# A change to a kernel

A Trainium2 kernel in Tile. Each change is traced through the code before it is run; then its result is given, and at the end why.

## The inputs

From the reference program:

~~~python
D_MODEL = 1024
BATCH = 1
SEQ = 256
DEPTH = 2
DEC_BATCH = 1
DEC_SEQ = 1024
PAST_LEN = 512
GRID_W = 64
HEAD_DIM = 64
BRANCH_W = 512
A_HEADS = BRANCH_W // HEAD_DIM
A_KV_HEADS = 2
A_KV_W = A_KV_HEADS * HEAD_DIM
A_WINDOW = 128
A_BLOCK = 128
B_HEADS = BRANCH_W // HEAD_DIM
NB_ROWS = 8
NB_COLS = 16
NB_QCOLS = 16
NB_KCOLS = 32
LRU_WIDTH = BRANCH_W
LRU_BLOCKS = 8
LRU_BW = LRU_WIDTH // LRU_BLOCKS
LRU_C = 8.0
CONV_W = 4
N_BRANCH = 3
Q_BLOCK = 128
ROPE_BASE = 10000.0
EPS = 1e-6
NEG_INF = -1e30
IN_SPLITS = (BRANCH_W, A_KV_W, A_KV_W, BRANCH_W,
             BRANCH_W, BRANCH_W, BRANCH_W, BRANCH_W,
             LRU_WIDTH, LRU_WIDTH,
             D_MODEL, D_MODEL, D_MODEL)
IN_COLS = sum(IN_SPLITS)
IN_OFFSETS = tuple(int(v) for v in np.cumsum(IN_SPLITS)[:-1])
kernel_name = "hybrid_diffusion_prefix_trunk_step"
~~~

The reference program's inputs, by name, type and shape:

~~~text
x_prompt: float32 [1, 256, 1024]
x_sample: float32 [1, 1024, 1024]
cache_ka: float32 [1, 2, 512, 2, 64]
cache_va: float32 [1, 2, 512, 2, 64]
cache_kb: float32 [1, 2, 512, 8, 64]
cache_vb: float32 [1, 2, 512, 8, 64]
state_lru: float32 [1, 2, 2, 512]
c: float32 [1, 1024]
c_ctx: float32 [1024]
norm_g: float32 [2, 1024]
w_ada: float32 [2, 1024, 3072]
b_ada: float32 [2, 3072]
w_in: float32 [2, 1024, 7424]
a_q_norm: float32 [2, 64]
a_k_norm: float32 [2, 64]
a_sink: float32 [2, 8]
b_q_norm: float32 [2, 64]
b_k_norm: float32 [2, 64]
b_rpb: float32 [2, 8, 15, 31]
lru_conv_w: float32 [2, 4, 512]
lru_conv_b: float32 [2, 512]
lru_wa: float32 [2, 2, 8, 64, 64]
lru_ba: float32 [2, 2, 512]
lru_wx: float32 [2, 2, 8, 64, 64]
lru_bx: float32 [2, 2, 512]
lru_lambda: float32 [2, 2, 512]
w_branch: float32 [2, 3, 512, 1024]
w_out: float32 [2, 1024, 1024]
~~~

## The kernel

This version passes the check below. Parts that the changes do not touch are left out, as marked.

~~~python
import heapq
from collections import deque
import numpy as np
import concourse.bass as bass
import concourse.tile as tile
from concourse import mybir
F32 = mybir.dt.float32
F32R = mybir.dt.float32r
AF = mybir.ActivationFunctionType
ALU = mybir.AluOpType
AX = mybir.AxisListType
P = 128
D = 1024
KD = D // P
NLAT = 1024
NCTX = 256
NTOK = NLAT + NCTX
NPAST = 512
DEPTH = 2
GRID_W = 64
ROWS = NLAT // GRID_W
HD = 64
CHUNKS = ((0, 512), (512, 512), (1024, 256))
# ... lines 24 to 26 left out
O_AQ, O_AK, O_AV, O_AG = 0, 512, 640, 768
O_BQ, O_BK, O_BV, O_BG = 1280, 1792, 2304, 2816
O_CX, O_CG = 3328, 3840
O_GATE = 4352
R_NG, R_BADA, R_CW, R_CB, R_BA, R_BX, R_LAM, R_ST, R_QN = 0, 8, 32, 48, 52, 60, 68, 76, 84
# ... lines 32 to 68 left out
class Weave:
# ... lines 70 to 74 left out
        self.need = deque()
# ... lines 76 to 92 left out
    def when(self, *keys):
        def at():
            if any(k not in self.marks for k in keys):
                return None
            return max([self.marks[k] for k in keys], default=0.0)
        return at
    def loads(self, q):
        return next((fn for _, fn in q if hasattr(fn, "load")), None)
# ... lines 101 to 132 left out
    def run(self, chains=(), drain=False):
        chains = [[iter(c), 0.0] for c in chains]
        def at(c):
            return c[1]() if callable(c[1]) else c[1]
        while True:
# ... lines 138 to 148 left out
            if not chains and not self.need and self.open is None and not (drain and (self.spare or self.soon)):
# ... lines 150 to 152 left out
            if not chains and not self.need and self.open is None and not (drain and (self.spare or self.soon)):
# ... lines 154 to 158 left out
def trunk(nc, tc, ctx, I, K, O):
    PSUM = bass.MemoryType.PSUM
    DRAM = bass.MemoryType.DRAM
    W = Weave()
    def pool(name, **kw):
        return tc.tile_pool(name=name, bufs=1, reuse_waits="tile", **kw)
    cp = ctx.enter_context(pool("const"))
    wp = ctx.enter_context(pool("weights"))
    dp = ctx.enter_context(tc.tile_pool(name="dram", bufs=1, space=DRAM))
    pp = ctx.enter_context(tc.tile_pool(name="psum", bufs=1, space=PSUM))
    def ps_tile(tag, name):
        return pp.tile([P, 512], F32, tag=tag, name=name, bufs=PSB[tag])
    dma = nc.sync.dma_start
# ... lines 172 to 174 left out
    def f32(ap):
        return ap.bitcast(F32)
# ... lines 177 to 192 left out
    nc.scalar.dma_start(cst[:, :384], K["k_const"][:, :384])
    nc.scalar.dma_start(cst[:, 384:], K["k_const"][:, 768:])
# ... lines 195 to 201 left out
    x_d = [[dram(f"x_d{l}_{k}") for k in range(KD)] for l in range(DEPTH)]
    y_d = [[[dram(f"y_d{l}_{b}_{f}") for f in range(4)] for b in range(3)] for l in range(DEPTH)]
    g_d = [[[dram(f"g_d{l}_{b}_{f}") for f in range(KD)] for b in range(3)] for l in range(DEPTH)]
    s_d = [[[dram(f"s_d{l}_{b}_{f}") for f in range(4)] for b in range(3)] for l in range(DEPTH)]
    q_d = [[[dp.tile([HD, 2, 2, NTOK], F32, name=f"q_d{l}_{b}_{p}") for p in range(4)] for b in range(2)]
# ... lines 207 to 209 left out
    v_d = [[[dp.tile([P, NTOK // P, 2, 2, HD], F32, name=f"v_d{l}_{b}_{p}") for p in range(4 if b else 1)]
# ... lines 211 to 213 left out
    def columns(l, ap, q):
        rows = ap.tile([P, P], F32, tag="rows", name=f"rows{l}")
        for r0, n, src in ((R_NG, 8, I["norm_g"][l]), (R_BADA, 24, I["b_ada"][l]), (R_CB, 4, I["lru_conv_b"][l])):
            q(rows[r0:r0 + n], src.rearrange("(k p) -> k p", p=P))
        q(rows[R_CW:R_CW + 16], I["lru_conv_w"][l].rearrange("j (f p) -> (j f) p", p=P))
        for r0, src in ((R_BA, I["lru_ba"]), (R_BX, I["lru_bx"]), (R_LAM, I["lru_lambda"])):
            q(rows[r0:r0 + 8], src[l].rearrange("d (f p) -> (d f) p", p=P))
        q(rows[R_ST:R_ST + 8], I["state_lru"][0, l].rearrange("d (f p) -> (d f) p", p=P))
        for i, nm in enumerate(("a_q_norm", "a_k_norm", "b_q_norm", "b_k_norm")):
            for h in range(2):
                q(rows[R_QN + i:R_QN + i + 1, h * HD:(h + 1) * HD], I[nm][l:l + 1])
        sk = cp.tile([P, 2, 8], F32, name=f"sink{l}")
        q(sk[:, 0], I["a_sink"][l:l + 1].to_broadcast([P, 8]))
        sink.append(sk)
        crows.append(rows)
    def derived(l):
# ... lines 230 to 234 left out
        colT.append(ct)
        dc = cp.tile([P, 68], F32, name=f"dcol{l}")
        dcol.append(dc)
    def constants(l):
        sk, ct, dc = sink[l], colT[l], dcol[l]
        tc.keep_in_program_order(nc.vector.tensor_scalar(sk[:, 1], sk[:, 0], -1.0, None, ALU.mult))
        for i, c in enumerate((-HD ** -0.5, 1.0, -HD ** -0.5, 1.0)):
            nc.vector.tensor_scalar(dc[:, i:i + 1], ct[:, R_QN + i:R_QN + i + 1], -0.5 * c, None, ALU.mult)
        nc.vector.tensor_scalar(dc[:, 4:12], ct[:, R_BA:R_BA + 8], -1.0, None, ALU.mult)
        nc.vector.tensor_scalar(dc[:, 12:20], ct[:, R_BX:R_BX + 8], 0.5, None, ALU.mult)
# ... lines 245 to 247 left out
        nc.vector.tensor_scalar(mx, lam, -1.0, None, ALU.mult)
# ... lines 249 to 252 left out
        nc.vector.tensor_tensor(z, z, y, ALU.mult)
        nc.vector.tensor_tensor(z2, z, z, ALU.mult)
        nc.vector.tensor_scalar(acc, z2, 1.0 / 17, 1.0 / 15, ALU.mult, ALU.add)
        for n in (13, 11, 9, 7, 5, 3, 1):
            nc.vector.tensor_tensor(acc, acc, z2, ALU.mult)
            nc.vector.tensor_scalar(acc, acc, 1.0 / n, None, ALU.add)
        nc.vector.tensor_tensor(acc, acc, z, ALU.mult)
        nc.vector.tensor_scalar(mx, mx, 0.0, None, ALU.max)
        nc.vector.scalar_tensor_tensor(acc, acc, 2.0, mx, ALU.mult, ALU.add)
        nc.vector.tensor_scalar(dc[:, 20:28], acc, -8.0, None, ALU.mult)
        nc.vector.tensor_scalar(dc[:, 28:36], acc, 8.0, None, ALU.mult)
    mod = [cp.tile([P, 24, 2], F32, name=f"mod{l}") for l in range(DEPTH)]
    sl = cp.tile([P, 16], F32, name="sl")
    def silu_cond(ap):
        rows = ap.tile([16, P], F32, tag="crow", name="crow")
        nc.scalar.dma_start(rows[0:8], I["c"][0].rearrange("(k p) -> k p", p=P))
        nc.scalar.dma_start(rows[8:16], I["c_ctx"].rearrange("(k p) -> k p", p=P))
# ... lines 270 to 276 left out
        nc.vector.tensor_tensor(sl, sl, cc, ALU.mult)
    def cond_columns(ap):
        sT = ap.tile([P, KD, 32], F32, tag="sT", name="sT")
# ... lines 280 to 282 left out
    def ada_load(l, n, i, kk, ap, bufs, q=dma):
        w = ap.tile([P, kk, 512], F32, tag="wa", name=f"wa{l}_{n}_{i}", bufs=bufs)
        src = I["w_ada"][l, i * kk * P:(i + 1) * kk * P, n * 512:(n + 1) * 512]
        return w, q(w, src.rearrange("(k p) m -> p k m", p=P))
# ... lines 287 to 290 left out
    def ada_parts(l, n, ps, ap, copy):
        m4 = ap.tile([P, 512], F32, tag="m4", name=f"m4{l}_{n}", bufs=2)
        copy(m4, ps)
        return m4
    def ada_columns(l, n, m4, tag):
# ... lines 296 to 300 left out
        nc.vector.tensor_tensor(mod[l][:, 4 * n:4 * n + 4], pt[:, 0:8].rearrange("p (f i) -> p f i", i=2),
                                b.unsqueeze(2).to_broadcast([P, 4, 2]), ALU.add)
        for f in range(4 * n, 4 * n + 4):
            if 8 <= f < 16:
                k = f - 8
                nc.vector.tensor_scalar(dcol[l][:, 36 + 2 * k:38 + 2 * k], mod[l][:, f], 1.0,
                                        colT[l][:, R_NG + k:R_NG + k + 1], ALU.add, ALU.mult)
        if n >= 4:
            f = 4 * n
            nc.vector.tensor_scalar(dcol[l][:, 52 + 2 * (f - 16):60 + 2 * (f - 16)],
                                    mod[l][:, f:f + 4].rearrange("p f i -> p (f i)"), 0.5, None, ALU.mult)
    def ada_chunk(l, n, ap, sT):
        ps = ps_tile("o", f"ada{l}_{n}")
        ahead = []
        for i in range(KD + T["aa"]):
            if i < KD:
                ahead.append(ada_load(l, n, i, 1, ap, T["ab"], nc.gpsimd.dma_start)[0])
# ... lines 318 to 323 left out
    def ada_chain(chunks, ap):
        yield W.now + 15000
        sT = cond_columns(ap) if chunks else None
        for l, n in chunks:
# ... lines 328 to 334 left out
    def load_w(w, c0, name):
        parts = []
        for k0 in range(0, w.shape[0] // P, 4):
            r = wp.tile([P, 4, P], F32, tag="wr", name=f"{name}_r{k0}", bufs=2)
            ordered(dma(r, w[k0 * P:(k0 + 4) * P, c0:c0 + P].rearrange("(k p) m -> p k m", p=P)))
            parts += split_w(r, f"{name}_{k0}")
        return parts
    def split_w(r, name, wp=wp):
        hi = wp.tile([P, 4, P], F32R, tag="wh", name=f"{name}_h", bufs=4)
        lo = wp.tile([P, 4, P], F32R, tag="wl", name=f"{name}_l", bufs=4)
        nc.scalar.copy(hi, r)
        nc.gpsimd.tensor_sub(lo, r, f32(hi))
        return [(hi[:, k], lo[:, k]) for k in range(4)]
    def split(hi, lo, x):
        nc.scalar.copy(hi, x)
        nc.vector.tensor_sub(lo, x, f32(hi))
# ... lines 351 to 358 left out
    def job(w, c0, chunks, rhs, evac, name, before=None, tall=False):
        Wt = []
        def load():
            if not Wt:
                Wt.extend(load_w(w, c0, f"w{name}"))
        def run():
            if before is not None:
                before()
            if tall:
                ps = [ps_tile(W.next_bank(), f"{name}_{ci}")[:, :CHUNKS[ci][1]] for ci in chunks]
                for k in zip(*[product(p, Wt, rhs(ci)) for p, ci in zip(ps, chunks)]):
                    yield
                for p, ci in zip(ps, chunks):
                    evac(ci, p)
                yield
                return
            for ci in chunks:
                N = CHUNKS[ci][1]
                ps = ps_tile(W.next_bank(), f"{name}_{ci}")
                yield from product(ps[:, :N], Wt, rhs(ci))
                evac(ci, ps[:, :N])
# ... lines 380 to 385 stand in the diff
    class Hidden:
        def __init__(self, hp, l):
            self.hp, self.l = hp, l
            self.lat = [self.pair(k, "l", NLAT) for k in range(KD)]
            self.ctx = [None] * KD
        def pair(self, k, part, N):
            return tuple(self.hp.tile([P, N], F32R, name=f"h{i}{part}{self.l}_{k}", tag=f"h{i}{part}{k}") for i in "hl")
        def before(self, i, k, name):
            return self.hp.tile([P, NCTX], F32, name=name, tag=f"h{i}c{k}")
        def at(self, k, ci):
            c0, N = CHUNKS[ci]
            if c0 < NLAT:
                return tuple(t[:, c0:c0 + N] for t in self.lat[k])
# ... lines 399 to 412 stand in the diff
        for k0 in (0, 4):
            Wt = []
            for c, _, name in blocks:
                r = sp.tile([P, 4, P], F32, tag="ww", name=f"w{name}_r{k0}", bufs=4)
                ordered(dma(r, w[k0 * P:(k0 + 4) * P, c:c + P].rearrange("(k p) m -> p k m", p=P)))
                Wt.append(split_w(r, f"w{name}_{k0}", sp if k0 else wp))
                yield
            for k in range(4):
                xh, xl = H.at(k0 + k, ci)
                for p, Wj in zip(ps, Wt):
# ... lines 423 to 425 left out
                    mm(p[:, :N], wl, xh, False, k0 + k == KD - 1)
                if k < 3:
                    yield
            if k0:
                for p, (_, evac, _) in zip(ps, blocks):
                    evac(ci, p[:, :N])
            yield
    def rstd(rs, ms, tmp):
        nc.scalar.activation(rs, ms, AF.Ln, bias=eps_c)
        nc.scalar.activation(rs, rs, AF.Exp, scale=-0.5)
        nc.scalar.activation(tmp, rs, AF.Square)
        nc.vector.scalar_tensor_tensor(tmp, ms, EPS, tmp, ALU.add, ALU.mult)
        nc.vector.tensor_scalar(tmp, tmp, -0.5, 1.5, ALU.mult, ALU.add)
        nc.vector.tensor_tensor(rs, rs, tmp, ALU.mult)
    def add_square(l, ci, k, x, acc, add):
        N = CHUNKS[ci][1]
        dst = acc if k == 0 else cp.tile([P, 512], F32, tag="g2", name=f"nsq{l}_{ci}_{k}", bufs=3)
        nc.scalar.activation(dst[:, :N], x, AF.Square)
        if k:
            add(acc[:, :N], acc[:, :N], dst[:, :N])
    def sum_squares(l, ci, xs, acc, add):
        for k in range(KD):
            add_square(l, ci, k, xs[k][:, :CHUNKS[ci][1]], acc, add)
    def token_rstd(l, ci, acc, tag="o", load=True):
        N = CHUNKS[ci][1]
        ps = ps_tile(tag, f"nps{l}_{ci}")
# ... lines 452 to 456 left out
    def norm_apply(l, ci, xs, rs, H, ks=range(KD)):
        c0, N = CHUNKS[ci]
        cond = 0 if c0 < NLAT else 1
        for k in ks:
            t = cp.tile([P, 512], F32, tag="g2", name=f"nt{l}_{ci}_{k}", bufs=3)
            nc.vector.scalar_tensor_tensor(t[:, :N], xs[k][:, :N], hcol(l, k, cond), rs[:, :N], ALU.mult, ALU.mult)
            hh, hl = H.at(k, ci)
            nc.scalar.activation(hh, t[:, :N], AF.Identity, bias=scol(l, k, cond))
            nc.vector.scalar_tensor_tensor(hl, t[:, :N], scol(l, k, cond), f32(hh), ALU.add, ALU.subtract)
        W.mark(("H", l, ci), 6000)
    def lru(l, H, rp):
        w_in = I["w_in"][l]
        dc, ct = dcol[l], colT[l]
        segs = ((0, 0, NLAT), (NLAT + 3, NLAT, NCTX))
        L = NTOK + 3
        tiles = {}
        def start(f):
            cx = rp.tile([P, NTOK + 6], F32, tag="cx", name=f"cx{l}_{f}")
            nc.vector.memset(cx[:, 0:2], 0.0)
            nc.vector.memset(cx[:, NLAT + 2:NLAT + 5], 0.0)
            nc.vector.memset(cx[:, NTOK + 5:NTOK + 6], 0.0)
            tiles["cx", f] = cx
        def cx_evac(f):
            def evac(ci, ps):
                c0, N = CHUNKS[ci]
                o = c0 + 2 if c0 < NLAT else c0 + 5
                nc.scalar.copy(tiles["cx", f][:, o:o + N], ps)
                if ci == 2:
                    W.mark(("cx", l, f), 1000)
            return evac
        for f in range(4):
            W.need.append((W.when(("H", l, 1), *([("conv", l, f - 1)] if f else [])),
                           job(w_in, O_CX + f * P, (0, 1, 2), lambda ci: H.cols(ci), cx_evac(f), f"cx{l}_{f}",
                               lambda f=f: start(f))))
        turn = [0]
        def conv(f):
            r = wp.tile([P, 4, P], F32, tag="wr", name=f"wl{l}_{f}", bufs=2)
            nc.gpsimd.memset(r, 0.0)
            for g, src in ((0, I["lru_wa"]), (1, I["lru_wx"])):
                for b in range(2):
                    dma(r[b * HD:(b + 1) * HD, 2 * g:2 * g + 2, b * HD:(b + 1) * HD],
                        src[l, :, 2 * f + b].rearrange("d k j -> k d j"))
            gh = rp.tile([P, 4, P], F32R, tag="gh", name=f"gh{l}_{f}", bufs=2)
            gl = rp.tile([P, 4, P], F32R, tag="gl", name=f"gl{l}_{f}", bufs=2)
            nc.scalar.copy(gh, r)
# ... lines 502 to 505 left out
            nc.vector.tensor_scalar(xc, cx[:, 0:L], w[0], ct[:, R_CB + f:R_CB + f + 1], ALU.mult, ALU.add)
            for j in range(1, 4):
                nc.vector.scalar_tensor_tensor(xc, cx[:, j:j + L], w[j], xc, ALU.mult, ALU.add)
            xh = rp.tile([P, L], F32R, tag="xh", name=f"xh{l}_{f}")
            xl = rp.tile([P, L], F32R, tag="xl", name=f"xl{l}_{f}")
            split(xh, xl, xc)
            W.mark(("conv", l, f))
            tiles[f] = (gh, gl, xc, xh, xl)
            tiles["at", f] = W.now + T["cv"]
        yield W.when(("cx", l, 0))
        conv(0)
        for f in range(4):
            yield tiles["at", f]
# ... lines 519 to 521 left out
            def gate(g, d, ci):
                c0, N = CHUNKS[ci]
                o = c0 if c0 < NLAT else c0 + 3
# ... lines 525 to 533 left out
            A, S = [], []
# ... lines 535 to 539 left out
            for d in range(2):
                nc.scalar.activation(R[d], R[d], AF.Ln, bias=1.0)
                nc.scalar.activation(R[d], R[d], AF.Exp, scale=-1.0)
                A.append(rp.tile([P, NTOK], F32, tag="lA", name=f"lA{l}_{f}_{d}", bufs=2))
                nc.scalar.activation(A[d], R[d], AF.Exp, scale=dc[:, 20 + 4 * d + f:21 + 4 * d + f])
                S.append(rp.tile([P, NTOK], F32, tag="lS", name=f"lS{l}_{f}_{d}", bufs=2))
                nc.gpsimd.tensor_tensor(S[d], A[d], A[d], ALU.mult)
            for d in range(2):
                nc.scalar.activation(R[d], R[d], AF.Tanh, scale=dc[:, 28 + 4 * d + f:29 + 4 * d + f])
                nc.vector.scalar_tensor_tensor(S[d], S[d], 1.0, R[d], ALU.add, ALU.mult)
# ... lines 550 to 554 left out
            if f < 3:
                yield W.when(("cx", l, f + 1))
                conv(f + 1)
            exp_ln(S[0])
            for d in range(2):
                nc.scalar.activation(S[d], S[d], AF.Ln, bias=tiny_c, scale=0.25)
                nc.scalar.activation(S[d], S[d], AF.Exp, scale=0.5)
                for o, c0, N in segs:
                    nc.vector.scalar_tensor_tensor(J[d][:, c0:c0 + N], J[d][:, c0:c0 + N], 1.0, xc[:, o:o + N],
                                                   ALU.add, ALU.mult)
                nc.vector.tensor_tensor(S[d], S[d], J[d], ALU.mult)
                st = ct[:, R_ST + 4 * d + f:R_ST + 4 * d + f + 1]
                for o, c0, N in segs:
# ... lines 568 to 570 left out
                    nc.vector.tensor_tensor_scan(h, a, u, st if c0 < NLAT else 0.0, ALU.mult, ALU.add)
                e = NTOK - 1 if d == 0 else NLAT
                dma(O[6][0, l, d, f * P:(f + 1) * P].rearrange("(p o) -> p o", o=1), R[d][:, e:e + 1])
            nc.vector.tensor_add(R[0], R[0], R[1])
            dma(y_d[l][2][f], R[0])
            W.mark(("lru", l, f))
            yield W.now + T["le"]
    def gate_evac(dst, name):
        def evac(ci, ps):
            c0, N = CHUNKS[ci]
            t = cp.tile([P, 512], F32, tag="g2", name=f"t{name}_{ci}", bufs=3)
# ... lines 582 to 605 stand in the diff
                me = cp.tile([P, 512], F32, tag="g2", name=f"{name}_me", bufs=3)
                nc.vector.tensor_scalar(me[:, :N], ms[:, :N], EPS, None, ALU.add)
                if not loaded:
                    exp_ln(me[:, :N])
                    loaded.append(True)
                rs = sq
                nc.scalar.activation(rs[:, :N], me[:, :N], AF.Ln)
                nc.scalar.activation(rs[:, :N], rs[:, :N], AF.Exp, scale=-0.5)
                nc.vector.tensor_tensor(raw[:, :N], raw[:, :N], rs[:, :N], ALU.mult)
                nc.scalar.activation(rs[:, :N], rs[:, :N], AF.Square)
                nc.vector.tensor_tensor(rs[:, :N], me[:, :N], rs[:, :N], ALU.mult)
                nc.vector.scalar_tensor_tensor(raw[:, :N], rs[:, :N], -3.0, raw[:, :N], ALU.add, ALU.mult)
                if rope_c0 is not None:
                    cs = ap.tile([P, 2, 512], F32, tag="stage", name=f"{name}_cs", bufs=2)
                    dma(cs, K["k_rope"][:, :, rope_c0:rope_c0 + N])
                    nc.vector.stream_shuffle(rs, raw, [(i + 16) % 32 for i in range(32)])
                    nc.gpsimd.tensor_tensor(rs, rs, cs[:, 1], ALU.mult)
                    nc.gpsimd.tensor_tensor(raw, raw, cs[:, 0], ALU.mult)
                    nc.gpsimd.tensor_add(raw, raw, rs)
                then(raw[:, :N])
            W.later(T["ms"], finish)
        def to_dram(x, N, name, put, psum=False):
            st = ap.tile([P, 2, 512], F32R, tag="stage", name=f"{name}_st", bufs=2)
            hi, lo = st[:, 0, :N], st[:, 1, :N]
            if psum:
                split(hi, lo, x)
# ... lines 632 to 634 left out
            for h in range(2):
                put(h, f32(st[h * HD:(h + 1) * HD, :, :N]))
        def k_put(br, p, c0, N):
            def put(h, part):
                dma(k_d[l][br][p][:, h, c0:c0 + N].rearrange("(a d) n -> d a n", a=2), part)
            return put
        def k_jobs(br, p, cond):
            name = f"{br}{l}_{p}"
            perm, rope = br == 1, br == 0
            c0w = O_BK + p * P if br else O_AK
            h0 = 2 * p if br else 0
            out = O[4] if br else O[2]
            def start():
                t = ap.tile([P, 4, P], F32, tag="qraw", name=f"kc{name}", bufs=2)
                src = I["cache_kb"] if br else I["cache_ka"]
                dma(t, src[0, l, :, h0:h0 + 2].rearrange("(j p) h d -> p j (h d)", p=P))
# ... lines 651 to 656 left out
            def evac(ci, ps):
                c0, N = CHUNKS[ci]
                def then(kn):
                    if c0 >= NLAT:
                        def to_tokens():
                            pt = ps_tile("t", f"kt{name}")
                            for j in range(2):
                                transpose(pt[:, j * P:(j + 1) * P], kn[:, j * P:(j + 1) * P], ident)
                            ko = ap.tile([P, 2, P], F32, tag="Y", name=f"ko{name}", bufs=2)
                            nc.scalar.copy(ko, pt[:, :2 * P].rearrange("p (j m) -> p j m", j=2))
                            dma(out[0, l, :, h0:h0 + 2].rearrange("(j p) h d -> p j (h d)", p=P), ko)
                        W.later(T["tok"], to_tokens)
# ... lines 669 to 676 stand in the diff
            c0w = O_BV + p * P if br else O_AV
            h0 = 2 * p if br else 0
            out = O[5] if br else O[3]
# ... lines 680 to 686 stand in the diff
                    for j in range(nb):
                        transpose(pt[:, j * P:(j + 1) * P], vr[:, j * P:(j + 1) * P], ident)
# ... lines 689 to 702 stand in the diff
            c0w = (O_BQ if br else O_AQ) + p * P
# ... lines 704 to 716 stand in the diff
                c.at, c.mask, c.bias = {}, None, [None, None]
            def staged(c, what):
                return W.when(*[(what, c.br, l, c.p, ci) for ci in range(3)])
            def load_k(c):
                src = k_d[l][c.br][c.p]
                c.K = {}
                for n, c0, N in (("past", NTOK, NPAST), ("lat", 0, NLAT), ("ctx", NLAT, NCTX)):
                    c.K[n] = ap.tile([P, 2, N], F32R, tag=f"K{n}", name=f"K{n}{c.name}")
                    dma(f32(c.K[n]), src[:, :, c0:c0 + N])
                c.at["K"] = W.now + 7000
            def load_v(c):
                h0 = 2 * c.p if c.br else 0
                t = ap.tile([P, 4, 2, HD], F32, tag="qraw", name=f"vc{c.name}", bufs=2)
                src = I["cache_vb"] if c.br else I["cache_va"]
                dma(t, src[0, l, :, h0:h0 + 2].rearrange("(j p) h d -> p j h d", p=P))
                c.V = {}
                for n, b0, nb in (("lat", 0, 8), ("ctx", 8, 2)):
                    c.V[n] = ap.tile([P, nb, 2, 2, HD], F32R, tag=f"V{n}", name=f"V{n}{c.name}")
                    dma(f32(c.V[n]), v_d[l][c.br][c.p][:, b0:b0 + nb])
                c.V["past"] = ap.tile([P, 4, 2, 2, HD], F32R, tag="Vpast", name=f"Vpast{c.name}")
                split(c.V["past"][:, :, :, 0], c.V["past"][:, :, :, 1], t)
                c.at["V"] = W.now + 7000
            def load_mask(c):
                if c.br:
                    c.mask = ap.tile([P, 2, 384], F32, tag="mask", name=f"mask{c.name}")
                    dma(c.mask, K["k_maskb"])
                else:
                    c.mask = ap.tile([P, 384], F32, tag="mask", name=f"mask{c.name}")
                    dma(c.mask, K["k_const"][:, 384:768])
            def load_bias(c, x):
                t = ap.tile([P, 2, 384], F32, tag="bias", name=f"bias{c.name}_{x}", bufs=2)
                dma(t[:, 0], bias_d[l][:, 2 * c.p + x].rearrange("p a b -> p (a b)"))
# ... lines 749 to 751 left out
            def v_block(c, b):
                return c.V["lat"][:, b] if b < 8 else c.V["ctx"][:, b - 8] if b < 10 else c.V["past"][:, b - 10]
        class Group:
            def __init__(g, br, p, t0, keys):
                g.br, g.p, g.t0, g.keys = br, p, t0, keys
                g.name = f"{br}{l}_{p}_{t0}"
                g.prompt = t0 >= 8
                g.nsum = (1 if g.prompt else 2) + (1 if br == 0 else 0)
                g.units = [[(x, t) for x in (0, 1)] for t in (0, 1)] if br == 0 else \
                    [[(x, t) for t in (0, 1)] for x in (0, 1)]
                g.P, g.soft = {}, {}
                g.ot = g.st = g.Q = None
            def blocks(g, t):
                tt = g.t0 + t
                if g.prompt:
# ... lines 767 to 772 stand in the diff
                for r in range(2):
                    dma(f32(g.Q[r * HD:(r + 1) * HD]), q_d[l][g.br][g.p][:, :, :, g.t0 * P:g.t0 * P + 256])
                g.q_at = W.now + 4000
            def score(g, s, i):
                br, p = g.br, g.p
                if g.st is None:
                    g.st = ap.tile([P, 36], F32, tag="st", name=f"st{g.name}", bufs=3)
                st = g.st
                sums = st[:, 16:16 + 4 * g.nsum].rearrange("p (t x n) -> p t x n", t=2, x=2)
                x, t = g.units[s][i]
                tt = g.t0 + t
                u = 2 * t + x
                qh, ql = g.Q[:, x, 0, t * P:(t + 1) * P], g.Q[:, x, 1, t * P:(t + 1) * P]
                kb = g.blocks(t)
                nl = len(kb) if g.prompt else len(kb) - 4
                pt = ap.tile([P, 7 * P], F32, tag="Pr", name=f"P{g.name}_{u}", bufs=2 * BEHIND + 2)
                kv = x if br else p // 2
                cm, m = st[:, u:u + 1], st[:, 4 + u:5 + u]
                if not g.prompt:
                    psc = ps_tile("s", f"sc{g.name}_{u}")
                    kp = g.keys.K["past"][:, kv]
                    mm(psc, qh, kp, True, False)
                    mm(psc, ql, kp, False, True)
# ... lines 796 to 802 stand in the diff
                    nc.vector.tensor_reduce(m, loc, AX.X, ALU.min)
                else:
                    m0 = P if tt == 0 else 0
                    mk = (g.keys.bias[x][:, 1 if tt in (0, 7) else 0] if br else g.keys.mask)[:, m0:m0 + nl * P]
                    nc.vector.tensor_tensor_reduce(loc, loc, mk, 1.0, cm, ALU.add, ALU.min, m)
                if br == 0:
                    h = 2 * p + x
                    nc.vector.tensor_tensor(m, m, sink[l][:, 1, h:h + 1], ALU.min)
                    nc.scalar.activation(sums[:, t, x, g.nsum - 1:g.nsum], sink[l][:, 0, h:h + 1], AF.Exp, bias=m)
                if not g.prompt:
                    nc.scalar.activation(pt[:, nl * P:(nl + 4) * P], psc, AF.Exp, bias=m, scale=-1.0,
                                         accum_out=sums[:, t, x, 1:2])
                nc.scalar.activation(pt[:, :nl * P], loc, AF.Exp, bias=m, scale=-1.0, accum_out=sums[:, t, x, 0:1])
                g.P[x, t] = pt
            def banks(g, s):
                kbs = [g.blocks(t) for _, t in g.units[s]]
# ... lines 819 to 823 left out
                for it in items:
                    if n + len(it[1]) > 4:
                        banks.append(cur)
                        cur, n = [], 0
                    cur.append(it)
                    n += len(it[1])
                return banks + [cur], kbs
            def to_keys(g, s, bi, bank, kbs):
# ... lines 832 to 839 left out
                split(pq[:, 0, :n * P], pq[:, 1, :n * P], pt[:, :n * P])
                return pq
            def values(g, s, bank, pq, first, last):
# ... lines 843 to 846 left out
                for ii, (b, us) in enumerate(bank):
                    w = len(us) * P
                    o = g.ot[:, s * 256 + us[0] * P:s * 256 + us[0] * P + w]
                    lhs = g.keys.v_block(b)[:, vh].rearrange("p a d -> p (a d)")
                    mm(o, lhs, pq[:, 0, n * P:n * P + w], first and ii == 0, False)
                    mm(o, lhs, pq[:, 1, n * P:n * P + w], False, last and ii == len(bank) - 1)
                    n += len(us)
            def finish(g):
                br, st = g.br, g.st
                tot = st[:, 32:36]
                nc.vector.tensor_reduce(tot, st[:, 16:16 + 4 * g.nsum].rearrange("p (u n) -> p u n", n=g.nsum), AX.X,
# ... lines 858 to 864 stand in the diff
                    if br == 0:
                        a, b = (g.ot[r:r + HD].rearrange("p (t x q) -> p t x q", t=2, x=2)[:, :, x] for r in (0, HD))
                        o = o.rearrange("p (t q) -> p t q", t=2)
                    else:
                        a, b = (g.ot[r:r + HD, x * 256:(x + 1) * 256] for r in (0, HD))
                    nc.scalar.copy(o, b)
                    nc.vector.tensor_tensor(o, a, o, ALU.add)
                def scale():
                    rt = ps_tile("t", f"rt{g.name}")
                    for t in range(2):
                        transpose(rt[:, t * P:(t + 1) * P], rb[:, 2 * t:2 * t + 2].rearrange("p x d -> p (x d)"), ident)
                    nc.vector.tensor_tensor(Y, Y, rt[:, :256], ALU.mult)
                    c0 = g.t0 * P
                    dma(y_d[l][br][g.p][:, c0:c0 + 256], Y)
# ... lines 879 to 881 left out
        def chain(groups):
            o_free = [0.0]
            after = {g: h.keys for g, h in zip(groups, groups[1:])}
            def step(i, s, prev):
# ... lines 886 to 891 left out
                if prev is not None:
# ... lines 893 to 897 left out
                    for j, bank in enumerate(bk):
# ... lines 899 to 905 left out
                        if pend is not None:
                            yield pend[2]
                            if j == 1 and r == 0:
                                yield max(o_free[0], h.keys.at["V"])
# ... lines 910 to 916 left out
                    if len(bk) == 1 and r == 0:
                        yield max(o_free[0], h.keys.at["V"])
                    values(pend[0], pend[1])
                    if r == 1:
# ... lines 921 to 923 left out
                        if nk is not None and nk is not h.keys:
                            yield nk.staged("V")
                            nk.load_v()
                elif not scored:
# ... lines 928 to 931 left out
            first = groups[0].keys
# ... lines 933 to 935 left out
            yield first.staged("K")
# ... lines 937 to 943 left out
            for i, g in enumerate(groups):
# ... lines 945 to 950 left out
                for s in range(2):
                    yield max(g.q_at, g.keys.at["K"], paced)
                    paced = W.now + T["pace"]
                    yield from step(i, s, behind.popleft() if len(behind) == BEHIND else None)
                    behind.append((g, s))
                    if nxt and nxt.keys is not g.keys:
                        if nxt.br:
                            nxt.keys.mask = g.keys.mask
                            nxt.keys.load_bias(s)
                        if s == 1:
                            if not nxt.br:
                                nxt.keys.load_mask()
                            yield nxt.keys.staged("K")
                            nxt.keys.load_k()
# ... lines 965 to 967 left out
        before = []
        for br in (1, 0):
            for p in range(4):
                if br or p == 0:
                    keys = Keys(br, p)
                cond = W.when(*before[-1:], ("H", l, 2))
                if br or p == 0:
                    k_jobs(br, p, cond)
                q_jobs(br, p, cond)
                if br or p == 0:
                    v_jobs(br, p, cond)
                before.append(("start", br, l, p))
                groups += [Group(br, p, t0, keys) for t0 in (0, 2, 8, 4, 6)]
# ... lines 981 to 986 stand in the diff
                dma(y, y_d[l][b][f])
                g = mp.tile([P, NTOK], F32, tag="gate", name=f"yr{l}_{b}_{f}", bufs=4)
                dma(g, s_d[l][b][f])
# ... lines 990 to 996 stand in the diff
        def parts(b, f):
            def run():
# ... lines 999 to 1007 stand in the diff
                Y.setdefault(b, []).append((yh, yl))
                yield
            return run
        def load_gate(b, k):
            g = mp.tile([P, NTOK], F32, tag="gate", name=f"gl{l}_{b}_{k}", bufs=4)
            dma(g, g_d[l][b][k])
            nc.scalar.activation(g, g, AF.Tanh, scale=0.5)
            gate[b, k] = g
        def evac(b, k):
            def run(ci, ps):
                c0, N = CHUNKS[ci]
                g = gate[b, k][:, c0:c0 + N]
                z = acc[k][:, c0:c0 + N]
                if b == 2:
                    nc.vector.scalar_tensor_tensor(z, g, 1.0, ps, ALU.add, ALU.mult)
                else:
                    nc.vector.scalar_tensor_tensor(g, g, 1.0, ps, ALU.add, ALU.mult)
                    nc.gpsimd.tensor_add(z, z, g)
                if b == 0:
                    split(Z[k][0][:, c0:c0 + N], Z[k][1][:, c0:c0 + N], z)
# ... lines 1028 to 1030 left out
        def start(b, k):
            load_gate(b, k)
            if b == 2:
                acc.append(mp.tile([P, NTOK], F32, tag="acc", name=f"acc{l}_{k}") if k == KD - 1 else
                           zpool().tile([P, NTOK], F32, tag="z", name=f"acc{l}_{k}", bufs=2 * KD))
            if b == 0:
                Z.append(tuple(zpool().tile([P, NTOK], F32R, tag="z", name=f"z{l}_{k}_{i}", bufs=2 * KD)
# ... lines 1038 to 1040 left out
        for b in (2, 1, 0):
            for k in range(KD):
                seq.append(job(I["w_branch"][l, b], k * P, (0, 1, 2), lambda ci, b=b: cols_of(Y[b], ci), evac(b, k),
                               f"br{l}_{b}_{k}", lambda b=b, k=k: start(b, k), (b and k == KD - 1) or (b < 2 and k == 0)))
                if b and k in (1, 3, 4, 5):
                    seq.append(gate_y(b - 1, (1, 3, 4, 5).index(k)))
                if b and k == 2:
                    seq.append(parts(b - 1, 0))
# ... lines 1049 to 1051 left out
    def output_jobs(l, cis, Z, xp, H, free):
# ... lines 1053 to 1055 left out
        def evac(k):
            def run(ci, ps):
                c0, N = CHUNKS[ci]
# ... lines 1059 to 1061 left out
                else:
                    xt = H.before("l", k, name)
                dma(xt, x_d[l][k][:, c0:c0 + N])
                nc.vector.scalar_tensor_tensor(xt, ps, gcol(l, k, 0 if c0 < NLAT else 1), xt, ALU.mult, ALU.add)
                xs[ci].append(xt)
# ... lines 1067 to 1070 left out
                dma(x_d[l + 1][k][:, c0:c0 + N], xt)
                if k == 0:
                    acc[ci] = (xp.tile([P, 512], F32, tag="nacc", name=f"nacc{l}_{ci}") if ci < 2 else
                               H.before("h", KD - 1, f"nacc{l}_{ci}"))
                add_square(l + 1, ci, k, xt, acc[ci], nc.vector.tensor_add)
                def finish():
                    token_rstd(l + 1, ci, acc[ci])
                    norm_apply(l + 1, ci, xs[ci], acc[ci], H)
                    W.mark(("x free", l, ci))
                if k == KD - 1:
                    W.later(T["nx"], finish)
            return run
        return [(W.when(*[("Z", l, j) for j in range(KD)], *([("x free", l, free)] if free is not None and k else [])),
                 job(I["w_out"][l], k * P, cis, lambda c: cols_of(Z, c), evac(k), f"po{l}_{cis[0]}_{k}"))
                for k in range(KD)]
    def write_out(ci, xs, h):
        c0, N = CHUNKS[ci]
        def block(j):
# ... lines 1089 to 1092 left out
            nc.scalar.copy(t, pt)
            dst = O[1][0, c0 + j * P:c0 + (j + 1) * P] if c0 < NLAT else O[0][0, j * P:(j + 1) * P]
            dma(dst[:, h * 512:(h + 1) * 512], t)
        for j in range(N // P):
            W.later(T["yo"] + T["yi"] * j, lambda j=j: block(j))
    def input_load(ci, sp):
        c0, N = CHUNKS[ci]
        tk = []
        for j in range(N // P):
            t = sp.tile([P, D], F32, tag="xtok", name=f"xtok{ci}_{j}", bufs=4)
            ordered(dma(t, I["x_sample"][0, c0 + j * P:c0 + (j + 1) * P] if c0 < NLAT else I["x_prompt"][0, j * P:(j + 1) * P]))
            tk.append(t)
        return tk
    def input_chunk(ci, tk, sp):
        c0, N = CHUNKS[ci]
        xs = []
        for k in range(KD):
            if c0 < NLAT:
# ... lines 1111 to 1118 left out
            (nc.scalar.copy if k % 2 else nc.vector.tensor_copy)(xt[:, :N], pt[:, :N])
            xs.append(xt)
        return xs
    def keep(ci, xs):
        c0, N = CHUNKS[ci]
        for k in range(KD):
            ordered(dma(x_d[0][k][:, c0:c0 + N], xs[k][:, :N]))
    def bias_tables():
        q = dma
# ... lines 1128 to 1133 left out
        q(rp_d[:, 8:23], I["b_rpb"].rearrange("l h a b -> (l h) a b"))
# ... lines 1135 to 1143 left out
        for l in range(DEPTH):
            for r in range(ROWS):
                W.later(100000 + 100000 * l + 3000 * r, lambda l=l, r=r: rows(l, r))
    def fill(n):
        for _ in range(n):
            W.dense()
    with tc.manual_schedule(engines={mybir.EngineType.PE}):
        sides = ("left", "right")
        hcm = pool("h0", side=sides[0])
        H = Hidden(hcm.__enter__(), 0)
        W.banks = ("d", "t")
        jobs = gate_jobs(0, H)
        with pool("start", side=sides[1]) as sp:
# ... lines 1157 to 1160 left out
            first = wide(I["w_in"][0], [(O_GATE + f * P, gate_evac(g_d[0][0][f], f"tgt0_0_{f}w"), f"gt0_0_{f}w")
                                        for f in range(4)], 0, H, sp)
            wa = {}
            def load_ada(n):
                wa[n] = []
                for i in range(4):
                    w, ins = ada_load(0, n, i, 2, sp, 6)
                    ordered(ins)
                    wa[n].append(w)
            def ada_products(n):
                ps = ps_tile("s", f"ada0_{n}")
                for k in range(KD):
                    ada_product(ps, sT, k, wa[n][k // 2][:, k % 2])
                return ada_parts(0, n, ps, sp, nc.scalar.copy)
# ... lines 1175 to 1191 left out
            norm_apply(0, 0, xs[0], acc[0], H, range(4))
# ... lines 1193 to 1200 left out
            norm_apply(0, 0, xs[0], acc[0], H, range(4, 8))
# ... lines 1202 to 1209 left out
            xs.append(input_chunk(1, tk, sp))
# ... lines 1211 to 1214 left out
            xs.append(input_chunk(2, tk, sp))
            acc.append(sp.tile([P, 512], F32, tag="nacc", name="nacc0_2", bufs=2))
# ... lines 1217 to 1221 left out
            norm_apply(0, 1, xs[1], acc[1], H)
            keep(1, xs[1])
            norm_apply(0, 2, xs[2], acc[2], H)
# ... lines 1225 to 1230 left out
        W.spare.extend((always, j((1, 2))) for j in jobs[:8])
        for l in range(DEPTH):
# ... lines 1233 to 1258 left out
            if l + 1 < DEPTH:
                hcm = pool(f"h{l + 1}", side=there)
                H = Hidden(hcm.__enter__(), l + 1)
# ... lines 1262 to 1290 left out
~~~

## The check

Each version is built for the chip and then run in the instruction-level simulator with its race detector on. The run must end, and the outputs must be finite and agree with the reference within bounds. A version can fail by a data race, a semaphore race, a deadlock, NaN or inf, wrong values, a read of memory that it has not written, or a refusal by the build. The simulator fills memory that was never written with NaN and refuses most reads of bytes that still belong to an earlier tile. Tile gives a tile its slot at its first write; tiles of one tag take their slots in the order in which the code first writes them, while other ready work may be reordered; a deadlock over slots is found when the kernel is built.

## Change 1, to the kernel above

~~~diff
--- before.py
+++ after.py
@@ -380,6 +380,10 @@
                 yield
         run.load = load
         return run
+    def blocked(t):
+        return t.rearrange("p (r a c) -> p a r c", r=8, a=8)
+    def in_blocks(t):
+        return t.rearrange("p (a r c) -> p a r c", a=8, r=8)
     def cols_of(X, ci):
         c0, N = CHUNKS[ci]
         return [(a[:, c0:c0 + N], b[:, c0:c0 + N]) for a, b in X]
@@ -399,14 +403,8 @@
             if self.ctx[k] is None:
                 self.ctx[k] = self.pair(k, "c", NCTX)
             return self.ctx[k]
-        def cols(self, ci, perm=False):
-            c0, N = CHUNKS[ci]
-            if not perm or c0 >= NLAT:
-                return [self.at(k, ci) for k in range(KD)]
-            a0 = c0 // P
-            def v(t):
-                return t.rearrange("p (r a c) -> p a r c", r=ROWS, a=8)[:, a0:a0 + 4]
-            return [(v(a), v(b)) for a, b in self.lat]
+        def cols(self, ci):
+            return [self.at(k, ci) for k in range(KD)]
     def wide(w, blocks, ci, H, sp):
         N = CHUNKS[ci][1]
         ps = [ps_tile(W.next_bank(), f"{name}_{ci}") for _, _, name in blocks]
@@ -582,24 +580,25 @@
             nc.scalar.copy(t[:, :N], ps)
             dma(dst[:, c0:c0 + N], t[:, :N])
         return evac
-    def gate_job(l, H, c0w, dst, name, perm=False, chunks=(0, 1, 2)):
-        return job(I["w_in"][l], c0w, chunks, lambda ci: H.cols(ci, perm), gate_evac(dst, name), name)
+    def gate_job(l, H, c0w, dst, name, chunks=(0, 1, 2)):
+        return job(I["w_in"][l], c0w, chunks, lambda ci: H.cols(ci), gate_evac(dst, name), name)
     def gate_jobs(l, H):
         out = [((lambda chunks=(0, 1, 2), b=b, f=f: gate_job(l, H, O_GATE + b * D + f * P, g_d[l][b][f],
                                                              f"gt{l}_{b}_{f}{chunks[0]}", chunks=chunks)))
                for b in range(3) for f in range(KD)]
         out += [((lambda chunks=(0, 1, 2), b=b, f=f, o=o: gate_job(l, H, o + f * P, s_d[l][b][f],
-                                                                   f"sg{l}_{b}_{f}{chunks[0]}", b == 1, chunks)))
+                                                                   f"sg{l}_{b}_{f}{chunks[0]}", chunks)))
                 for b, o in ((2, O_CG), (1, O_BG), (0, O_AG)) for f in range(4)]
         return out
     def attention(l, H, ap):
         w_in = I["w_in"][l]
         loaded = []
-        def qk_norm(ps, N, gain, rope_c0, name, then):
+        def qk_norm(ps, N, gain, rope_c0, name, then, blocks=False):
             raw = ap.tile([P, 512], F32, tag="qraw", name=f"{name}_raw", bufs=2)
             sq = ap.tile([P, 512], F32, tag="qsq", name=f"{name}_sq", bufs=2)
-            nc.scalar.activation(sq[:, :N], ps, AF.Square)
-            nc.vector.tensor_scalar(raw[:, :N], ps, gain, None, ALU.mult)
+            src, to = (blocked(ps), in_blocks) if blocks else (ps, lambda t: t)
+            nc.scalar.activation(to(sq[:, :N]), src, AF.Square)
+            nc.vector.tensor_scalar(to(raw[:, :N]), src, gain, None, ALU.mult)
             def finish():
                 ms = ps_tile("t", f"{name}_ms")
                 mm(ms[:, :N], blk, sq[:, :N], True, True)
@@ -669,8 +668,8 @@
                     to_dram(kn, N, f"k{name}_{ci}", k_put(br, p, c0, N))
                     W.mark(("K", br, l, p, ci), 4000)
                 qk_norm(ps, N, dcol[l][:, 2 * br + 1:2 * br + 2], c0 if rope and c0 < NLAT else None,
-                        f"k{name}_{ci}", then)
-            W.need.append((cond, job(w_in, c0w, (0, 1, 2), lambda ci: H.cols(ci, perm), evac, f"k{name}", start)))
+                        f"k{name}_{ci}", then, perm and c0 < NLAT)
+            W.need.append((cond, job(w_in, c0w, (0, 1, 2), lambda ci: H.cols(ci), evac, f"k{name}", start)))
         def v_jobs(br, p, cond):
             name = f"{br}{l}_{p}"
             perm = br == 1
@@ -680,7 +679,8 @@
             def evac(ci, ps):
                 c0, N = CHUNKS[ci]
                 vr = ap.tile([P, 512], F32, tag="qraw", name=f"vr{name}_{ci}", bufs=2)
-                nc.scalar.copy(vr[:, :N], ps)
+                lat = perm and c0 < NLAT
+                nc.scalar.copy(in_blocks(vr) if lat else vr[:, :N], blocked(ps) if lat else ps)
                 def finish():
                     pt = ps_tile("t", f"vt{name}_{ci}")
                     nb = N // P
@@ -689,14 +689,18 @@
                     src = pt[:, :N].rearrange("p (j h d) -> p j h d", j=nb, h=2)
                     st = ap.tile([P, 4, 2, 2, HD], F32R, tag="stage", name=f"vs{name}_{ci}", bufs=2)
                     split(st[:, :nb, :, 0], st[:, :nb, :, 1], src)
-                    dma(v_d[l][br][p][:, c0 // P:c0 // P + nb], f32(st[:, :nb]))
+                    if lat:
+                        for h in range(2):
+                            dma(v_d[l][br][p][ci * HD:(ci + 1) * HD, h:8:2], f32(st[h * HD:(h + 1) * HD]))
+                    else:
+                        dma(v_d[l][br][p][:, c0 // P:c0 // P + nb], f32(st[:, :nb]))
                     if c0 >= NLAT:
                         vo = ap.tile([P, 2, P], F32, tag="Y", name=f"vo{name}", bufs=2)
                         nc.scalar.copy(vo, pt[:, :2 * P].rearrange("p (j m) -> p j m", j=2))
                         dma(out[0, l, :, h0:h0 + 2].rearrange("(j p) h d -> p j (h d)", p=P), vo)
                     W.mark(("V", br, l, p, ci), 4000)
                 W.later(T["v"], finish)
-            W.need.append((cond, job(w_in, c0w, (0, 1, 2), lambda ci: H.cols(ci, perm), evac, f"v{name}")))
+            W.need.append((cond, job(w_in, c0w, (0, 1, 2), lambda ci: H.cols(ci), evac, f"v{name}")))
         def q_jobs(br, p, cond):
             name = f"{br}{l}_{p}"
             perm, rope = br == 1, br == 0
@@ -704,13 +708,18 @@
             def evac(ci, ps):
                 c0, N = CHUNKS[ci]
                 def put(h, part):
-                    dma(q_d[l][br][p][:, h, :, c0:c0 + N], part)
+                    if perm and c0 < NLAT:
+                        for i in range(2):
+                            dma(q_d[l][br][p][:, h, i, 0:NLAT].rearrange("d (a i k) -> d a i k", i=2, k=HD)[:, :, ci],
+                                part[:, i].rearrange("d (a k) -> d a k", k=HD))
+                    else:
+                        dma(q_d[l][br][p][:, h, :, c0:c0 + N], part)
                 def then(qn):
                     to_dram(qn, N, f"q{name}_{ci}", put)
                     W.mark(("Q", br, l, p, ci), 4000)
                 qk_norm(ps, N, dcol[l][:, 2 * br:2 * br + 1], c0 if rope and c0 < NLAT else None,
-                        f"q{name}_{ci}", then)
-            W.need.append((cond, job(w_in, c0w, (0, 1, 2), lambda ci: H.cols(ci, perm), evac, f"q{name}")))
+                        f"q{name}_{ci}", then, perm and c0 < NLAT)
+            W.need.append((cond, job(w_in, c0w, (0, 1, 2), lambda ci: H.cols(ci), evac, f"q{name}")))
         class Keys:
             def __init__(c, br, p):
                 c.br, c.p, c.name = br, p, f"{br}{l}_{p}"
@@ -767,6 +776,8 @@
                     return [8, 9]
                 return [b for b in (tt - 1, tt, tt + 1) if 0 <= b < 8] + [10, 11, 12, 13]
             def staged(g):
+                if g.br and not g.prompt:
+                    return W.when(("Q", 1, l, g.p, 0), ("Q", 1, l, g.p, 1))
                 return W.when(("Q", g.br, l, g.p, 2 if g.prompt else g.t0 // 4))
             def load_q(g):
                 g.Q = ap.tile([P, 2, 2, 256], F32R, tag="Q", name=f"Q{g.name}", bufs=2)
@@ -796,7 +807,12 @@
                     nc.vector.tensor_reduce(cm, psc, AX.X, ALU.min)
                 psl = ps_tile("s", f"sl{g.name}_{u}")
                 loc = psl[:, :nl * P]
-                kl = g.keys.K["ctx"][:, kv] if g.prompt else g.keys.K["lat"][:, kv, kb[0] * P:(kb[0] + nl) * P]
+                if g.prompt:
+                    kl = g.keys.K["ctx"][:, kv]
+                elif br:
+                    kl = g.keys.K["lat"][:, kv].rearrange("p (i a k) -> p a i k", i=2, a=8)[:, kb[0]:kb[0] + nl]
+                else:
+                    kl = g.keys.K["lat"][:, kv, kb[0] * P:(kb[0] + nl) * P]
                 mm(loc, qh, kl, True, False)
                 mm(loc, ql, kl, False, True)
                 if g.prompt:
@@ -858,7 +874,7 @@
                                         ALU.add)
                 nc.vector.reciprocal(tot, tot)
                 rb = ap.tile([P, 4, HD], F32, tag="rb", name=f"rb{g.name}")
-                nc.vector.tensor_copy(rb, tot.unsqueeze(2).to_broadcast([P, 4, HD]))
+                nc.vector.tensor_scalar(rb, tot.unsqueeze(2).to_broadcast([P, 4, HD]), 0.5 if br else 1.0, None, ALU.mult)
                 Y = ap.tile([P, 256], F32, tag="Y", name=f"Y{g.name}", bufs=2)
                 for x in range(2):
                     o = Y[x * HD:(x + 1) * HD]
@@ -981,6 +997,10 @@
         return chain(groups)
     def merge_jobs(l, mp, zpool, rest, swap):
         Y, Z, acc, gated, gate = {}, [], [], {}, {}
+        def of_rows(x):
+            return x[:, 0:NLAT].rearrange("p (r a c) -> p a r c", r=ROWS, a=8)
+        def in_cols(x):
+            return x[:, 0:NLAT].rearrange("p (a r c) -> p a r c", a=8, r=ROWS)
         def gate_y(b, f):
             def run():
                 y = mp.tile([P, NTOK], F32, tag="yg", name=f"yg{l}_{b}_{f}", bufs=3)
@@ -990,7 +1010,11 @@
                 t = mp.tile([P, NTOK], F32, tag="gate", name=f"yt{l}_{b}_{f}", bufs=4)
                 nc.scalar.activation(t, g, AF.Tanh, scale=0.5)
                 nc.vector.scalar_tensor_tensor(g, t, 1.0, g, ALU.add, ALU.mult)
-                nc.vector.scalar_tensor_tensor(y, y, 0.5, g, ALU.mult, ALU.mult)
+                if b == 1:
+                    nc.vector.tensor_tensor(in_cols(y), in_cols(y), of_rows(g), ALU.mult)
+                    nc.vector.tensor_tensor(y[:, NLAT:], y[:, NLAT:], g[:, NLAT:], ALU.mult)
+                else:
+                    nc.vector.scalar_tensor_tensor(y, y, 0.5, g, ALU.mult, ALU.mult)
                 gated[b, f] = y
                 yield
             return run
@@ -999,9 +1023,7 @@
                 yh, yl = (mp.tile([P, NTOK], F32R, tag="yl", name=f"y{i}{l}_{b}_{f}", bufs=10) for i in "hl")
                 y = gated[b, f]
                 if b == 1:
-                    def v(x):
-                        return x[:, 0:NLAT].rearrange("p (r a c) -> p a r c", r=ROWS, a=8)
-                    split(v(yh), v(yl), y[:, 0:NLAT].rearrange("p (a r c) -> p a r c", a=8, r=ROWS))
+                    split(of_rows(yh), of_rows(yl), in_cols(y))
                     split(yh[:, NLAT:], yl[:, NLAT:], y[:, NLAT:])
                 else:
                     split(yh, yl, y)
~~~

### Trace

1. The hunks in order.
 - Adds `blocked` and `in_blocks`: views of 512 columns, with r=8, a=8, c=8.
 - `Hidden.cols` loses `perm`; every rhs is now in natural token order.
 - `gate_job`/`gate_jobs` lose `perm`; `s_d[l][1]` is affected.
 - `qk_norm` gains `blocks`; it touches `ps`, `sq` (tag qsq) and `raw` (tag qraw).
 - K jobs pass `perm and c0 < NLAT`; `k_d[l][1]` changes its order.
 - V evac permutes into `vr` and issues two DMAs into `v_d`.
 - Q `put` issues two strided DMAs into `q_d`.
 - `Group.staged` waits on two marks.
 - `score` takes a new `kl` view of `K["lat"]`.
 - `rb` is scaled by 0.5 for br 1.
 - Merge gains `of_rows`/`in_cols`; `gate_y` gets a b == 1 branch, and `parts` is rewritten with the helpers.
 No tag, bufs count, tile size or PSUM bank changes, so no space sum is due.

2. Target order. The old view split 1024 latents as (r=16, a=8, c=8) and took `a0:a0 + 4`, so permuted token = a*128 + r*8 + c. A natural chunk ci holds tokens 512ci to 512ci+511, which are grid rows 8ci to 8ci+7. Inside it, `blocked` with `in_blocks` gives index a*64 + r'*8 + c. With r = 8ci + r', the full permuted index is a*128 + ci*64 + k, where k = r'*8 + c. Every later store or load must honour this.

3. `qk_norm`. Is the split legal and complete? `job` passes `ps[:, :N]` with N=512 for ci 0 and 1, so 8*8*8 = 512 matches. ScalarE reads PSUM fp32 with steps 8, 64, 1 and writes `sq[:, :512]` contiguously; VectorE reads the same bank and writes `raw`. Both may read PSUM and write SBUF. Each operand has partition plus three free dims, the rank that the earlier `split(v(yh), ...)` used on both engines. All 512 columns are written before `mm(ms[:, :N], blk, sq[:, :N], ...)` reads them. Normalisation works per token, so permuting tokens first leaves each value unchanged. Rope applies only where br is 0, and there `blocks` is false. For ci=2, `blocks` is false and N=256 takes the plain path. Nothing wrong here.

4. Q store. For ci=0, h=0, i=0: the destination `q_d[...][:, h, i, 0:NLAT]` viewed as (a i k), i=2, k=64, then `[:, :, ci]`, gives [64, 8, 64] at offset a*128 + ci*64 + k. The source `part[:, i]`, 512 columns as (a k), gives [64, 8, 64] at a*64 + k. Element a=3, k=5, ci=1 goes from 197 to 3*128+64+5 = 453, which agrees with step 2. The last, a=7, k=63, ci=1, lands at 1023. The loop over i covers hi and lo, and the caller's loop covers h. Chunk 2 goes to 1024:1280. All of `q_d` is covered.

5. Could `load_q` now read columns not yet stored? Group t0=0 reads columns 0 to 255, holding a=0,1 with both halves, so it needs chunks 0 and 1. `staged` for br 1 non-prompt waits on `("Q", 1, l, g.p, 0)` and `(..., 1)`; prompt group t0=8 waits on 2 and reads 1024:1280. Each mark follows `to_dram` in program order, so Tile sees the writes before the read. Br 0 keeps `t0 // 4` with natural chunks. Closed by the new return line.

6. Can the stronger wait form a cycle? Q jobs for p are gated on the start mark of the pair before it in `before`, if there is one, and `("H", l, 2)`, not on anything group p produces. One job runs chunks 0, 1, 2 in turn, so mark 1 follows mark 0 without the chain's help. K was already staged on all three chunks at the chain's start. The chain lines calling `staged` for a following group are left out; the printed gates contain no edge back from a group to its own Q job.

7. K. `k_put` stores at `c0:c0 + N`, so `k_d` latents are ordered (i, a, k): i*512 + a*64 + k. `K["lat"]` loads all 1024 columns, and `kl` views them as "p a i k" and takes `kb[0]:kb[0] + nl`. For tt=0: kb starts [0,1], nl=2, [P,2,2,64] = 256 columns against `loc` 256. For tt=4: blocks 3..5, [P,3,2,64] = 384. For tt=7: 6..7, 256. Column order is a, then i, then k, which is the permuted order the bias and mask assume. Is a multi-dimensional moving operand accepted with a flat output? The old rhs [P,4,16,8] into `ps[:, :N]` had the same three free dims. Output is at most 384 fp32, within one bank. `K["past"]` and `K["ctx"]` keep their positions. The order is consistent on both sides.

8. V. `vr` is 512 wide, so `in_blocks(vr)` writes it all. Transpose j takes columns j*128..: a=2j in the first 64, a=2j+1 in the next. After transposing, token partition = (a%2)*64 + k, which `split` places in `st[:, j]`. The DMA for h sends `st[h*64:(h+1)*64]` ([64,4,2,2,64]) to partitions ci*64..ci*64+63 of blocks `h:8:2`, that is 2j+h. Check a=5, ci=1, k=7: j=2, h=1, source partition 71; destination row 71 of block 5. Permuted 5*128+64+7 gives block 5, row 71. Blocks 0..7 are fully covered by two chunks times two h; 8 and 9 come from ci=2. The SBUF side keeps its partitions in dim 0, as the Trainium skill requires for a DMA. `load_v` waits on V marks for all three chunks, and `nb` is 4 whenever `lat` holds.

9. Gate and merge. `s_d[l][1]` is now natural order, while `y_d[l][1]` remains a,r,c because groups still write `c0 = g.t0 * P`. `gate_y` multiplies `in_cols(y)`, steps 128, 8, 1, by `of_rows(g)`, steps 8, 64, 1, both [P,8,16,8]. Token a=2, r=3, c=1: y index 281, g index 3*64+17 = 209, the same grid position. In-place output uses the identical pattern as its input, so there is no shifted overlap. All operands are SBUF tiles starting at one partition. Columns 1024: are multiplied separately. `parts` then scatters y into row order exactly as before.

10. Is the factor 0.5 lost or doubled? The old product was 0.5*y*g. The b == 1 branch has no 0.5, but `rb` is `tot` reciprocal times 0.5 when br is 1, for prompt groups too, and `Y` is multiplied by its transpose once. Branches 0 and 2 keep the 0.5 in `scalar_tensor_tensor`, and `rb` uses 1.0 for br 0. The broadcast input stays an SBUF read with element step 0, and `tensor_scalar` with immediates is a VectorE form already used. One factor per branch.

11. Stale names: do any callers still pass `perm`? `gate_jobs` passes `chunks=` and `H.cols(ci)` takes one argument in the lru, k, v and q jobs. `perm` is defined in `k_jobs`, `v_jobs` and `q_jobs`. `lat` is set in `evac` before `finish` closes over it.

12. Weighing: the riskiest new access is the group's Q read across both chunks, closed by the two-mark `W.when`. The K view and the V row split agree with a*128 + ci*64 + k at the values tried. No fault was found; the remaining doubt lies in the left-out scheduler lines. The forecast is a pass.

Verdict before the run: it passes the check (chance of passing: 90 in 100).

### Result

The version passed the check. It also gave the right result on a Trainium2 chip.

## Why change 1 passed

A near version produced NaN or inf:

~~~text
NonfiniteError: q_d0_1_0_188 has 32768 nan elements, 50%
~~~

From that version to this one:

~~~diff
--- before.py
+++ after.py
@@ -777,4 +777,6 @@
                 return [b for b in (tt - 1, tt, tt + 1) if 0 <= b < 8] + [10, 11, 12, 13]
             def staged(g):
+                if g.br and not g.prompt:
+                    return W.when(("Q", 1, l, g.p, 0), ("Q", 1, l, g.p, 1))
                 return W.when(("Q", g.br, l, g.p, 2 if g.prompt else g.t0 // 4))
             def load_q(g):
~~~

The change makes chunk ci of a br 1 projection hold grid rows 8ci to 8ci+7. Its Q store therefore fills only every second run of 64 columns, at a*128 + ci*64. Each latent group reads `g.t0 * P:g.t0 * P + 256`, two values of a, so it needs the stores of both chunk 0 and chunk 1.

The line that keeps this right is `return W.when(("Q", 1, l, g.p, 0), ("Q", 1, l, g.p, 1))`. The function that `W.when` returns gives None until both marks exist, so the code emits `load_q` after both stores. Tile then orders the DRAM read behind writes it has already traced; it cannot order a read behind a write that the code emits later. This rule follows from the code and from dependency tracking.

The near version kept `g.t0 // 4`. For t0=0 that waits on mark 0 only, which was enough when chunk 0 held permuted tokens 0 to 511. The message names `q_d0_1_0`, that is layer 0, br 1, p 0. One load in `load_q` reads 64*2*2*256 = 65536 elements, and half of them is the 32768 NaN reported: the ci=1 runs, still unwritten. The t0=0 group is the likely reader, because the message names no group.

K and V already wait on all three chunks, and their new orders agree with the reads.

The trace in hindsight. The forecast was right. Step 5 decided it: it asked whether `load_q` could read columns not yet stored and closed that with the two-mark wait, which the near version lacks. One detail of step 11 is false: only the first list in `gate_jobs` passes `chunks=`, while the `sg` list passes `chunks` by position after the name. That is still right, because `gate_job` lost `perm` and `chunks` now stands in that place. The recounted values hold: 453 in step 4, row 71 of block 5 in step 8, and 281 against 209 in step 9. Step 6 rested on left-out chain lines when it excluded a cycle. Step 7 took the order that bias and mask assume from lines not printed. The completed run with correct values settles both, as well as the legality of the three-dimensional K operand. The chip's correct result comes from its own run.

To carry over. When a change alters which elements one chunk's store fills in a DRAM tile, recompute for each later load which chunks' stores cover its range, and check that the load is emitted only after the marks of all of them.
